# A change to a kernel

A Trainium2 kernel in raw Bass. Each change is traced through the code before it is run; then its result is given, and at the end why.

## The inputs

From the reference program:

~~~python
D_MODEL = 1024
BATCH = 1
SEQ = 1024
DEPTH = 2
GRID_W = 64
CTX_LEN = 256
MIX_W = D_MODEL
N_MIXERS = 4
GROUP_W = MIX_W // N_MIXERS
HEAD_DIM = 64
N_HEADS = GROUP_W // HEAD_DIM
GLA_DK = HEAD_DIM // 2
GLA_QK_W = N_HEADS * GLA_DK
GLA_RANK = 16
GLA_NORMALIZER = 16.0
GLA_CHUNK = 64
MLSTM_CHUNK = 64
CONV_K = 3
SGU_CHUNK = 128
D_FF = 256 * ((8 * D_MODEL // 3 + 255) // 256)
N_EXPERTS = 8
TOP_K = 2
D_FF_EXPERT = 7 * D_MODEL // 2
N_DENSE = (DEPTH + 1) // 2
N_MOE = DEPTH // 2
EPS = 1e-6
IN_SPLITS = (GLA_QK_W, GLA_QK_W, GROUP_W, GROUP_W, 2 * GLA_RANK,
             GROUP_W, GROUP_W, GROUP_W, GROUP_W, 4 * N_HEADS,
             GROUP_W, GROUP_W,
             GROUP_W)
REC_W = 2 * GLA_QK_W + 2 * GROUP_W + 2 * GLA_RANK + 4 * GROUP_W + 4 * N_HEADS
D_IN = REC_W + 3 * GROUP_W
F32 = jnp.float32
kernel_name = 'hybrid_parallel_mixer_dit_block'
_drawn_inputs = setup_inputs
def setup_inputs(seed: int = 0) -> dict:
    key = jax.random.key(seed)
    ks = jax.random.split(key, 25)
    nrm = jax.random.normal
    s = D_MODEL ** -0.5
    fbias = jnp.zeros((DEPTH, 2, 2, N_HEADS), F32).at[:, :, 1, :].set(jnp.linspace(3.0, 6.0, N_HEADS))
    return {
        'x': nrm(ks[0], (BATCH, SEQ, D_MODEL), F32),
        'c': nrm(ks[1], (BATCH, D_MODEL), F32),
        'ctx': nrm(ks[2], (BATCH, CTX_LEN, D_MODEL), F32),
        'c_ctx': nrm(ks[3], (D_MODEL,), F32),
        'w_ada': nrm(ks[4], (DEPTH, D_MODEL, 6 * D_MODEL), F32) * s,
        'b_ada': 0.02 * nrm(ks[5], (DEPTH, 6 * D_MODEL), F32),
        'norm_mix_g': 1.0 + 0.1 * nrm(ks[6], (DEPTH, D_MODEL), F32),
        'norm_ffn_g': 1.0 + 0.1 * nrm(ks[7], (DEPTH, D_MODEL), F32),
        'w_in': nrm(ks[8], (DEPTH, D_MODEL, D_IN), F32) * s,
        'w_out': nrm(ks[9], (DEPTH, MIX_W, D_MODEL), F32) * MIX_W ** -0.5,
        'gla_w_lr': nrm(ks[10], (DEPTH, 2, GLA_RANK, GLA_QK_W), F32) * GLA_RANK ** -0.5,
        'gla_b_lr': 0.1 * nrm(ks[11], (DEPTH, 2, GLA_QK_W), F32),
        'gla_norm_g': 1.0 + 0.1 * nrm(ks[12], (DEPTH, GROUP_W), F32),
        'mlstm_conv': nrm(ks[13], (DEPTH, CONV_K, CONV_K, 2 * GROUP_W), F32) / CONV_K,
        'mlstm_gate_b': fbias + 0.1 * nrm(ks[14], (DEPTH, 2, 2, N_HEADS), F32),
        'sgu_w': nrm(ks[15], (DEPTH, N_HEADS, SGU_CHUNK, SGU_CHUNK), F32) * SGU_CHUNK ** -0.5,
        'sgu_b': 1.0 + 0.1 * nrm(ks[16], (DEPTH, N_HEADS, SGU_CHUNK), F32),
        'ffn_w_gate': nrm(ks[17], (N_DENSE, D_MODEL, D_FF), F32) * s,
        'ffn_w_up': nrm(ks[18], (N_DENSE, D_MODEL, D_FF), F32) * s,
        'ffn_w_down': nrm(ks[19], (N_DENSE, D_FF, D_MODEL), F32) * D_FF ** -0.5,
        'moe_router': nrm(ks[20], (N_MOE, D_MODEL, N_EXPERTS), F32) * s,
        'moe_w_gate': nrm(ks[21], (N_MOE, N_EXPERTS, D_MODEL, D_FF_EXPERT), F32) * s,
        'moe_w_up': nrm(ks[22], (N_MOE, N_EXPERTS, D_MODEL, D_FF_EXPERT), F32) * s,
        'moe_w_down': nrm(ks[23], (N_MOE, N_EXPERTS, D_FF_EXPERT, D_MODEL), F32) * D_FF_EXPERT ** -0.5,
        'final_norm_g': 1.0 + 0.1 * nrm(ks[24], (D_MODEL,), F32),
    }
def setup_inputs(seed=0):
    import zlib
    import numpy as np
    out = dict(_drawn_inputs(seed))
    spreads = {}
    factors = {}
    for name, (base, spread) in spreads.items():
        noise = np.random.default_rng([zlib.crc32(name.encode()), seed]).standard_normal(out[name].shape)
        drawn = base * np.exp(spread * noise) if base else spread * noise
        out[name] = __import__('jax').numpy.asarray(drawn.astype(out[name].dtype))
    for name, factor in factors.items():
        out[name] = (out[name] * factor).astype(out[name].dtype)
    return out
~~~

## The kernel

This version passes the check below. Parts that the changes do not touch are left out, as marked.

~~~python
from contextlib import ExitStack
import concourse.bass as bass
import numpy as np
from concourse import mybir
F32 = mybir.dt.float32
F32R = mybir.dt.float32r
I32 = mybir.dt.int32
U32 = mybir.dt.uint32
ACT = mybir.ActivationFunctionType
ALU = mybir.AluOpType
AX = mybir.AxisListType
P = 128
# ... lines 13 to 15 left out
T = CTX + SEQ
NT = T // P
# ... lines 18 to 21 left out
NH, HD = 4, 64
# ... lines 23 to 25 left out
NE = 8
# ... lines 27 to 43 left out
def constants():
# ... lines 45 to 80 left out
    ch = np.zeros((P, 2, P))
    for h in range(2):
        i = slice(h * HD, (h + 1) * HD)
        ch[i, 0, i] = np.cos(ang)
        ch[i, 1, i] = -np.sin(ang)
# ... lines 86 to 114 left out
    def sem(self, name):
        s = self.sem_stack.enter_context(self.nc.semaphore(f"{self.name}_{name}"))
        self.sems.append(s)
        return s
# ... lines 119 to 134 left out
        self.eng, self.sem, self.n = eng, sem, 0
# ... lines 136 to 141 left out
def bc(ap, n):
    return ap.unsqueeze(2).to_broadcast([ap.shape[0], ap.shape[1], n])
# ... lines 144 to 159 left out
def phase_modulation(nc, io, S):
    NCK = FIRST_CHUNKS
    with Phase(nc, "ada") as ph:
# ... lines 163 to 168 left out
        mod, ps, vec, act = S["mod"], S["ps"], S["vec"], S["act"]
        cond = vec[:, 0:2 * KD].rearrange("p (j k) -> p j k", j=2)
        bias = vec[:, 2 * KD:2 * KD + 96].rearrange("p (l m) -> p l m", l=2)
        with nc.Block() as block:
# ... lines 173 to 201 left out
            def _(act_e):
# ... lines 203 to 207 left out
                for i in range(NCK):
# ... lines 209 to 211 left out
                    nc.scalar.copy(rows[:, i % 2, :], ps[:, i % 2, :]).then_inc(rows_ready, 1)
            @block.vector
            def _(dve):
                dve.wait_ge(small, 16)
                for i in range(NCK):
                    dve.wait_ge(col_done, i + 1)
                    nc.vector.tensor_tensor(mod[:, 0, 4 * i:4 * i + 4, :], ps[:, 4 + i % 2, 0:8].rearrange("p (m j) -> p m j", j=2),
                                            bc(bias[:, 0, 4 * i:4 * i + 4], 2), ALU.add).then_inc(evac, 1)
# ... lines 220 to 224 left out
def phase_norm_project(nc, io, S, l, src, FM, TM, vx, ctx_out):
# ... lines 226 to 258 left out
    with Phase(nc, f"proj{l}") as ph:
# ... lines 260 to 270 left out
        w_hi, split, pdone, tl, ch, cv, silu_done = (ph.sem(n) for n in (
# ... lines 272 to 275 left out
        ps, ones = S["ps"], S["c"]("ones")
# ... lines 277 to 280 left out
        with nc.Block() as block:
# ... lines 282 to 302 left out
            def _(pool):
                nc.gpsimd.memset(vx[:, :, :, HD:HD + 1], 1.0).then_inc(ones_set, 1)
# ... lines 305 to 364 left out
            def _(act):
# ... lines 366 to 387 left out
                for p, (w, i) in enumerate(pieces):
# ... lines 389 to 392 left out
                    nc.scalar.copy(wh[:, p % 2, :], raw[:, p % RAW, :]).then_inc(w_hi, 1)
# ... lines 394 to 413 left out
            def _(dve):
# ... lines 415 to 424 left out
                def scale(g, ks):
# ... lines 426 to 498 left out
def order(direction, j):
    if direction == 0:
        return j
    return NCT - 1 - j if j < NCT else NT - 1 - (j - NCT)
def phase_side(nc, io, S, l, FM, TM, M, ctx_out):
# ... lines 504 to 509 left out
    with Phase(nc, f"side{l}") as ph:
# ... lines 511 to 531 left out
        ld, wsl, zer, zst, ch_d, ch_a = (ph.sem(n) for n in (
            "vectors_loaded", "sgu_loaded", "vectors_zeroed", "stacks_zeroed", "dve_step", "act_step"))
# ... lines 534 to 540 left out
        ps, c = S["ps"], S["c"]
        chan = c("chan")
        mx, tg, dcol, qd, kd, em = M["mx"], M["tg"], M["dcol"], M["qd"], M["kd"], M["em"]
# ... lines 544 to 547 left out
        with nc.Block() as block:
# ... lines 549 to 583 left out
            def _(pe):
# ... lines 585 to 605 left out
                for g in range(NH):
                    x = nc.tensor.transpose(ps[:, 6, g * P:(g + 1) * P], ws[:, g, :], c("ident"))
# ... lines 608 to 635 left out
                for g in range(NH):
                    if g == 3:
                        pe.wait_ge(zout, 1)
                    v0 = 1024 + g * HD
                    nc.tensor.matmul(ps[:, SGU_BANK[g], :].rearrange("p (n c) -> p n c", c=HD), wsT[:, g, :], TM[:, NCT:NT, v0:v0 + HD],
                                     start=True, stop=True).then_inc(mixed, 1)
                if ctx_out:
                    pe.wait_ge(zout, 2)
                    for g in range(NH):
                        v0 = 1024 + g * HD
                        nc.tensor.matmul(ps[:, 1, g * P:(g + 1) * P].rearrange("p (n c) -> p n c", c=HD), wsT[:, g, :], TM[:, 0:NCT, v0:v0 + HD],
# ... lines 647 to 649 left out
                for q in range(NT // 2):
                    if q >= 2:
                        pe.wait_ge(tev, q - 1)
                    for i in range(2):
                        for s, stack in enumerate((sa, sb_)):
                            n = 2 * q + i
                            x = nc.tensor.transpose(ps[:, 2 + q % 2, (2 * i + s) * P:(2 * i + s + 1) * P], stack[:, n * P:(n + 1) * P], c("ident"))
# ... lines 657 to 661 left out
                for j in range(4):
                    x = nc.tensor.matmul(ps[:, 4, j * NT:(j + 1) * NT], selp[0:MG, j, :], dec[:, :], start=True, stop=True)
                x.then_inc(dmm, 1)
            @block.scalar
            def _(act):
                step = Chain(act, ch_a)
                def z_out(half):
                    act.wait_ge(dused, 4 * half + 4)
                    for k in range(2):
                        a = CTX + half * 512
                        nc.scalar.copy(FM[:, 6 + k, a:a + 512], ps[:, 2 * half + k, :]).then_inc(zout, 1)
                for q in range(NY):
                    act.wait_ge(ymm, q + 1)
                    nc.scalar.copy(Y[:, q, :], ps[:, 6 + q % 2, :]).then_inc(yev, 1)
# ... lines 676 to 679 left out
                for d in range(2):
                    for g, (a, n) in enumerate(GROUPS):
                        act.wait_ge(zmin, 3 * d + g + 1)
                        nc.scalar.activation(kd[:, d, a:a + n], ps[:, 3 * d + g, :n], ACT.Abs, bias=blr[:, d:d + 1]).then_inc(zabs, 1)
                step(nc.scalar.activation(le, FM[64:64 + MG, 8, :], ACT.Abs, bias=gb[64:64 + MG, :]))
                act.wait_ge(zabs, 6)
                nc.scalar.activation(kd[:, :, :], kd[:, :, :], ACT.Exp, scale=-1.0)
                step(nc.scalar.activation(le, le, ACT.Exp, scale=-1.0))
                nc.scalar.activation(kd[:, :, :], kd[:, :, :], ACT.Ln, bias=c("one")).then_inc(zln, 1)
                nc.scalar.activation(le, le, ACT.Ln, bias=c("one")[0:MG, :]).then_inc(lln, 1)
                act.wait_ge(tr, 1)
                nc.scalar.copy(wsT[:, :, :], ps[:, 6, :].rearrange("p (g t) -> p g t", t=P)).then_inc(wev, 1)
                z_out(0)
                act.wait_ge(emr, 1)
                nc.scalar.activation(em[:, :, :, :], em[:, :, :, :], ACT.Exp, scale=1.0 / 16).then_inc(exr, 1)
                act.wait_ge(mids, 1)
                for d in range(2):
                    nc.scalar.activation(qd[:, d, :], z[:, d, :], ACT.Exp, scale=1.0 / 16)
                    nc.scalar.activation(kd[:, d, :], z[:, d, :], ACT.Exp, scale=-1.0 / 16).then_inc(qk_exp, 1)
                z_out(1)
                if ctx_out:
                    act.wait_ge(cdone, 1)
                    nc.scalar.copy(FM[:, 6:8, 0:CTX], ps[:, 4, :].rearrange("p (k t) -> p k t", t=CTX)).then_inc(zout, 1)
                act.wait_ge(stk, 1)
                nc.scalar.activation(dec[:, :], dec[:, :], ACT.Exp).then_inc(decr, 1)
                for i, (rows, scale) in enumerate(((sa[64:64 + MG, :], 1.0), (sb_[0:MG, :], -1.0), (sb_[64:64 + MG, :], 1.0))):
                    act.wait_ge(stk, i + 1)
                    nc.scalar.activation(rows, rows, ACT.Exp, scale=scale).then_inc(stx, 1)
                for q in range(NT // 2):
                    act.wait_ge(trd, q + 1)
                    nc.scalar.copy(tg[:, 2 * q:2 * q + 2, :, :, :].rearrange("p n a d h -> p (n a d) h"),
                                   ps[:, 2 + q % 2, :].rearrange("p (m r) -> p m r", r=32)[:, :, 0:NH]).then_inc(tev, 1)
                act.wait_ge(tev, NT // 2)
                act.wait_ge(exr, 1)
            @block.vector
            def _(dve):
# ... lines 716 to 724 left out
                for n in tiles:
                    x = nc.vector.bn_stats(stats[:, n, :], TM[:, n, 1024:1280])
# ... lines 727 to 739 left out
                for n in tiles:
                    nc.vector.tensor_scalar(TM[:, n, 1024:1280], TM[:, n, 1024:1280], mv[:, n, 0:1], rstd[:, n:n + 1],
# ... lines 742 to 744 left out
                step(nc.vector.tensor_tensor(z[:, :, :], z[:, :, :], kd[:, :, :], ALU.subtract))
                for n in range(NT):
                    t = slice(n * P, (n + 1) * P)
                    nc.vector.tensor_tensor_scan(kd[:, 0, t], c("ones"), z[:, 0, t], 0.0, ALU.mult, ALU.add)
                    x = nc.vector.tensor_tensor_scan(kd[:, 1, t][:, ::-1], c("ones"), z[:, 1, t][:, ::-1], 0.0, ALU.mult, ALU.add)
                step(x)
                for d, (mid, end) in enumerate(((63, 127), (64, 0))):
                    et = by_tile(kd[:, d, :])
                    nc.vector.tensor_copy(em[:, d, 0, :], et[:, :, mid])
                    nc.vector.tensor_copy(em[:, d, 1, :], et[:, :, end])
                    x = nc.vector.tensor_tensor(em[:, d, 2, :], et[:, :, end], et[:, :, mid], ALU.subtract)
                step(x)
                for d in range(2):
                    x = nc.vector.tensor_tensor(by_tile(z[:, d, :]), by_tile(kd[:, d, :]), bc(em[:, d, 0, :], P), ALU.subtract)
# ... lines 759 to 772 left out
                both_ways(cum, lambda p0, p1, a, b: one[p0:p1, :].to_broadcast([p1 - p0, b - a]), lf, ALU.mult, ALU.add)
# ... lines 774 to 779 left out
                nc.vector.tensor_copy(mprev[0:32, 1:NT], mlast[0:32, 0:NT - 1])
                nc.vector.tensor_copy(mprev[32:MG, 0:1], mlast[32:MG, 1:2])
                nc.vector.tensor_copy(mprev[32:MG, NT - 1:NT], mlast[32:MG, 0:1])
                step(nc.vector.tensor_copy(mprev[32:MG, NCT:NT - 1], mlast[32:MG, NCT + 1:NT]))
                nc.vector.tensor_tensor(dec[:, :], mprev[:, :], mlast[:, :], ALU.subtract)
                nc.vector.tensor_tensor(by_tile(sa[64:64 + MG, :]), bc(mprev[:, :], P), m3, ALU.subtract).then_inc(stk, 1)
                nc.vector.tensor_tensor(sb_[0:MG, :], cum[:, :], mx[:, :], ALU.add).then_inc(stk, 1)
                nc.vector.tensor_tensor(by_tile(sb_[64:64 + MG, :]), by_tile(g_in), bc(mlast[:, :], P), ALU.subtract).then_inc(stk, 1)
                for d in range(2):
                    dve.wait_ge(qk_exp, d + 1)
                    nc.vector.scalar_tensor_tensor(out=qd[:, d, :], in0=FM[:, 0, :], scalar=32.0 ** -0.5, in1=qd[:, d, :], op0=ALU.mult, op1=ALU.mult)
                    x = nc.vector.tensor_tensor(kd[:, d, :], FM[:, 1, :], kd[:, d, :], ALU.mult)
                dve.wait_ge(wsl, 32)
                for g in range(NH):
                    dve.wait_ge(mixed, g + 1)
                    u = TM[:, NCT:NT, 768 + g * HD:768 + (g + 1) * HD]
                    nc.vector.scalar_tensor_tensor(out=u, in0=ps[:, SGU_BANK[g], :].rearrange("p (n c) -> p n c", c=HD),
                                                   scalar=bs[:, g:g + 1], in1=u, op0=ALU.add, op1=ALU.mult).then_inc(gated, 1)
                if ctx_out:
                    for g in range(NH):
                        dve.wait_ge(mixed, 2 * NH)
                        u = TM[:, 0:NCT, 768 + g * HD:768 + (g + 1) * HD]
                        nc.vector.scalar_tensor_tensor(out=u, in0=ps[:, 1, g * P:(g + 1) * P].rearrange("p (n c) -> p n c", c=HD),
                                                       scalar=bs[:, g:g + 1], in1=u, op0=ALU.add, op1=ALU.mult).then_inc(gated, 1)
                dve.wait_ge(dmm, 1)
                step(nc.vector.tensor_copy(dcol[:, :, :], ps[:, 4, 0:4 * NT].rearrange("p (j n) -> p j n", n=NT)))
                dve.wait_ge(gated, NSG)
def phase_scan(nc, io, S, l, FM, TM, M):
    U = 2 * NT
    with Phase(nc, f"scan{l}") as ph:
        kdt = ph.sb("kdt", [P, 2, P])
        kw = ph.sb("kw", [P, 2, NH, HD])
        sg = ph.sb("sg", [P, 2, NH, P])
        ex = ph.sb("ex", [P, 2, NH, P])
        tmp = ph.sb("tmp", [P, NH, 65])
        num = ph.sb("num", [P, NH, 65])
        den = ph.sb("den", [P, NH])
        dsg = ph.sb("dsg", [P, 2 * P])
        dsm = ph.sb("dsm", [P, 2, 130])
        Sg = ph.sb("Sg", [P, 2, 2 * P])
        Sp = ph.sb("Sp", [P, 2, 2 * P])
# ... lines 821 to 886 stand in the diff
                        nc.tensor.matmul(ps[:, OC, j * 130:(j + 1) * 130], FM[:, mq[j], t], Sm[:, d, j, :], start=True, stop=True)
                    pe.wait_ge(v_sg, u + 1)
                    for h in range(NH):
# ... lines 890 to 926 stand in the diff
                    with nc.allow_non_contiguous_dma(reason="a column set as a vector"):
                        sp.dma_start(cols(S["g2_d"]), S["mod"][:, 1, 40:48, 0]).then_inc(filled, 16)
                for u in range(U):
                    d, n, t = unit(u)
                    if u >= RING:
                        sp.wait_ge(a_ex, u - RING + 1)
                    sp.dma_start(mxr[:, u % RING, :, :], S["mx_d"][4 * d:4 * d + 4, t].unsqueeze(0).to_broadcast([P, NH, P])).then_inc(mld[u % RING], 16)
                if l == 1:
                    sp.wait_ge(filled, 16)
            @block.gpsimd
            def _(pool):
                for u in range(U):
                    d, n, t = unit(u)
                    if u >= 2:
                        pool.wait_ge(pe_sm, u - 1)
                        pool.wait_ge(pe_sg, u - 1)
                    nc.gpsimd.tensor_tensor(qg[:, d, :, :], qd[:, d, t].unsqueeze(1).to_broadcast([P, NH, P]), bc(c("row4"), P), ALU.mult)
                    for j in range(2):
                        x = nc.gpsimd.tensor_tensor(qm[:, d, 2 * j:2 * j + 2, :], FM[:, mq[j], t].unsqueeze(1).to_broadcast([P, 2, P]),
                                                    bc(c("row2"), P), ALU.mult)
                    x.then_inc(g_q, 1)
                    pool.wait_ge(mld[u % RING], 16 * (u // RING + 1))
                    nc.gpsimd.tensor_tensor(mxr[:, u % RING, :, :], mxr[:, u % RING, :, :],
                                            c("negF" if d == 0 else "negB").unsqueeze(1).to_broadcast([P, NH, P]), ALU.add).then_inc(g_mx, 1)
            @block.vector
            def _(dve):
                step = Chain(dve, ch)
                nc.vector.memset(sg[:, :, :, :], 0.0)
                nc.vector.memset(Sg[:, :, :], 0.0)
                nc.vector.memset(Sp[:, :, :], 0.0)
# ... lines 957 to 968 stand in the diff
                    nc.vector.copy_predicated(sg[:, d, :, :], keep[d].bitcast(I32).unsqueeze(1).to_broadcast([P, NH, P]),
                                              ps[:, SG, :].rearrange("p (h t) -> p h t", t=P)).then_inc(v_sg, 1)
# ... lines 971 to 1010 stand in the diff
    first, others = tiles[0], range(tiles[1][0], NT)
    NJ = KD * G
    NCK = ADA_CHUNKS - FIRST_CHUNKS if l == 0 else 0
    AHEAD = 2 if NCK else 0
    jobs, rows_after, columns_after = [], {}, {}
    for i in range(AHEAD):
        jobs += [("rows", i), ("columns", i)]
    for i in range(AHEAD, NCK):
        p = KD + 1 + 2 * (i - AHEAD)
        rows_after[p], columns_after[p + 1] = i, i
    var_after = {KD * (g + 1) + 5: g for g in range(G - 1)}
    for p in range(NJ):
        jobs.append(("product", p))
        if p in rows_after:
            jobs.append(("rows", rows_after[p]))
        if p in columns_after:
            jobs.append(("columns", columns_after[p]))
        if p in var_after:
            jobs.append(("variance", var_after[p]))
    jobs.append(("variance", G - 1))
    TURN_AFTER = (1, 4, 6)
    KINDS = ((6, "fourier"), (4, "gated"), (2, "mlstm"), (0, "gla"))
    with Phase(nc, f"tail{l}") as ph:
        mh = ph.sb("mix_hi", [P, KD, 512], F32R)
        ml = ph.sb("mix_lo", [P, KD, 512], F32R)
        raw2 = ph.sb("w_raw", [P, KD, P])
        wp = ph.sb("w_parts", [P, 2, 2, KD, P], F32R)
        xb = ph.sb("x_odd", [P, KD, 512])
        sq = ph.sb("sq", [P, 2, 512])
        ng = ph.sb("ng", [P, 256])
        ms = ph.sb("ms", [P, NT, NH])
# ... lines 1042 to 1049 left out
        ng_ld, ch, squared, var, sd, sig, sil, gla_gate, mlstm_out, gla_out = (ph.sem(n) for n in (
            "gain_loaded", "dve_step", "gla_squared", "var_ready", "sd_ready", "sigmoid_ready", "silu_ready", "gla_gate_ready", "mlstm_ready", "gla_ready"))
# ... lines 1052 to 1057 left out
        ps, ident, ones = S["ps"], S["c"]("ident"), S["c"]("ones")
        mod, norm, og, om = S["mod"], S["norm"], M["og"], M["om"]
        ogh = og.rearrange("p n (h c) -> p n h c", c=HD)
# ... lines 1061 to 1067 left out
        with nc.Block() as block:
            @block.sync
            def _(sp):
# ... lines 1071 to 1090 left out
                sp.dma_start(ng[:, :], io["gla_norm_g"][l].rearrange("(a n) -> a n", a=1).to_broadcast([P, 256])).then_inc(ng_ld, 16)
# ... lines 1092 to 1113 left out
            def _(pool):
                pool.wait_ge(ng_ld, 16)
                for i, s in enumerate(parts):
                    n = s.stop - s.start
                    pool.wait_ge(sig, i + 1)
                    nc.gpsimd.tensor_tensor(om[:, s, :], om[:, s, :], TM[:, s, 512:768], ALU.mult).then_inc(mlstm_out, 1)
                    pool.wait_ge(sil, i + 1)
                    nc.gpsimd.tensor_tensor(TM[:, s, 256:512], TM[:, s, 256:512], ng[:, :].unsqueeze(1).to_broadcast([P, n, 256]), ALU.mult).then_inc(gla_gate, 1)
# ... lines 1122 to 1132 left out
            def _(pe):
                def turn(g, c):
                    k0, kind = KINDS[c]
                    if g:
                        pe.wait_ge(lo, 4 * (g - 1) + c + 1)
                    part = min(g, 1)
                    if kind == "mlstm":
                        pe.wait_ge(mlstm_out, part + 1)
                    if kind == "gla":
                        pe.wait_ge(gla_out, g + 1)
                    for i, n in enumerate(tiles[g]):
                        for j in range(2):
                            src = {"gated": TM[:, n, 768:1024], "mlstm": om[:, n, :], "gla": og[:, n, :]}[kind][:, j * P:(j + 1) * P]
                            t = nc.tensor.transpose(ps[:, k0 + j, i * P:(i + 1) * P], src, ident)
                    t.then_inc(turned, 1)
                def product(p, bank):
# ... lines 1149 to 1159 left out
                    if g + 1 < G and d in TURN_AFTER:
                        turn(g + 1, TURN_AFTER.index(d) + 1)
                turn(0, 1)
                for j, job in enumerate(jobs):
# ... lines 1164 to 1167 left out
                    if job == ("product", 0):
                        turn(0, 2)
                        turn(0, 3)
# ... lines 1171 to 1183 left out
            def _(act):
                def weights_hi(p):
# ... lines 1186 to 1188 left out
                    nc.scalar.copy(wp[:, p % 2, 0, :, :], raw[p % RAW]).then_inc(w_hi, 1)
                def mix_hi(g):
# ... lines 1191 to 1193 left out
                    for c, (k0, kind) in enumerate(KINDS):
# ... lines 1195 to 1198 left out
                        nc.scalar.copy(mh[:, k0:k0 + 2, :n], src).then_inc(hi, 1)
                def square_gla(i):
                    nc.scalar.activation(TM[:, parts[i], 0:256], og[:, parts[i], :], ACT.Square).then_inc(squared, 1)
                def sigmoid(i):
                    nc.scalar.activation(TM[:, parts[i], 512:768], TM[:, parts[i], 512:768], ACT.Sigmoid).then_inc(sig, 1)
                def silu(i):
                    nc.scalar.activation(TM[:, parts[i], 256:512], TM[:, parts[i], 256:512], ACT.Silu).then_inc(sil, 1)
# ... lines 1206 to 1208 left out
                def read_rows(i):
# ... lines 1210 to 1212 left out
                    nc.scalar.copy(ada_rows[:, :], ps[:, acc["rows", i], :]).then_inc(ada_rr, 1)
# ... lines 1214 to 1248 left out
            def _(dve):
                step = Chain(dve, ch)
# ... lines 1251 to 1259 left out
                def gla_var(i):
                    s = parts[i]
                    dve.wait_ge(squared, i + 1)
                    step(nc.vector.tensor_reduce(ms[:, s, :], TM[:, s, 0:256].rearrange("p n (h c) -> p n h c", c=HD), AX.X, ALU.add))
                    nc.vector.tensor_scalar(ms[:, s, :], ms[:, s, :], 1.0 / HD, EPS, ALU.mult, ALU.add).then_inc(var, 1)
# ... lines 1265 to 1267 left out
                def gla_tiles(g):
# ... lines 1269 to 1271 left out
                    step(nc.vector.tensor_tensor(o, o, bc(ms[:, s, :].rearrange("p n h -> p (n h)"), HD), ALU.mult))
                    nc.vector.tensor_tensor(og[:, s, :], og[:, s, :], TM[:, s, 256:512], ALU.mult).then_inc(gla_out, 1)
                def add_bias(i):
                    m = 4 * (FIRST_CHUNKS + i)
                    dve.wait_ge(ada_col, i + 1)
                    nc.vector.tensor_tensor(mod[:, 0, m:m + 4, :], ps[:, acc["columns", i], 0:8].rearrange("p (m j) -> p m j", j=2),
                                            bc(S["vec"][:, 2 * KD + m:2 * KD + m + 4], 2), ALU.add).then_inc(ada_ev, 1)
# ... lines 1279 to 1333 left out
def phase_ffn_up(nc, io, S, hh, hl):
    NC = DFF // P
    with Phase(nc, "up") as ph:
# ... lines 1337 to 1354 left out
        ps = S["ps"]
        srcs = [io[n][0].rearrange("(k p) n -> p k n", p=P) for n in ("ffn_w_gate", "ffn_w_up")]
        with nc.Block() as block:
# ... lines 1358 to 1423 left out
            def _(act):
                for s in range(2):
                    act.sem_inc(st[s], 16)
                def weights_hi(i, s):
                    act.wait_ge(wl[s], i * 32 + 32)
                    act.wait_ge(wused, i * 2 + (s + 1))
                    nc.scalar.copy(wh[:, s, :, :, :], wst[:, s, :, :, :]).then_inc(hi, 1)
# ... lines 1431 to 1458 left out
                def ada_rows_read(i):
                    act.wait_ge(ada_mm, i * 1 + 2)
                    nc.scalar.copy(ada_rows[:, :], ps[:, 6, :]).then_inc(ada_rr, 1)
# ... lines 1462 to 1482 left out
            def _(dve):
# ... lines 1484 to 1489 left out
                def scale(g):
# ... lines 1491 to 1521 left out
                def ada_add(i):
                    dve.wait_ge(ada_col, i * 1 + 1)
                    nc.vector.tensor_tensor(S["mod"][:, 1, bass.ds(i * 4, 4), :], ps[:, 7, 0:8].rearrange("p (m j) -> p m j", j=2),
                                            bc(S["vec"][:, bass.ds(i * 4 + (2 * KD + 48), 4)], 2), ALU.add).then_inc(ada_ev, 1)
# ... lines 1526 to 1549 left out
def phase_ffn_down(nc, io, S):
# ... lines 1551 to 1553 left out
    with Phase(nc, "down") as ph:
# ... lines 1555 to 1564 left out
        ps, mod = S["ps"], S["mod"]
        with nc.Block() as block:
# ... lines 1567 to 1602 left out
            def _(act):
                for c, (g, f) in enumerate(chunks):
# ... lines 1605 to 1613 left out
                    nc.scalar.copy(ah[:, s, :n], ast[:, c % RING, :n]).then_inc(hi, 1)
# ... lines 1615 to 1632 left out
def phase_moe(nc, io, S, R, l):
# ... lines 1634 to 1639 left out
    with Phase(nc, "moe") as ph:
# ... lines 1641 to 1667 left out
        rld, rzero, lgd, lgr, lg, ch, sel_ready, pre, dif, exr, slots, tabled, rtr, rv, sc = (ph.sem(n) for n in (
# ... lines 1669 to 1672 left out
        ps, c, ident, ones = S["ps"], S["c"], S["c"]("ident"), S["c"]("ones")
# ... lines 1674 to 1708 left out
        with nc.Block() as block:
            @block.sync
            def _(sp):
# ... lines 1712 to 1730 left out
                with sp.Fori(0, NUNIT) as b:
# ... lines 1732 to 1736 left out
                    following = sp.value_load(R["expert"][0:1, bass.ds(b + 1, 1)], min_val=0, max_val=NE - 1)
# ... lines 1738 to 1847 left out
                    def step(q, at, chunk):
                        pe.wait_ge(split, chunk + (RING + gu_chunk(q, 0) + 1))
                        gate_up(q, 0, 0, KD // 2)
                        pe.wait_ge(split, chunk + (RING + gu_chunk(q, 1) + 1))
                        gate_up(q, 0, KD // 2, KD - 1)
                        with pe.If(second):
                            gate_up(q, 0, KD - 1, KD)
                            if q == 0:
                                pe.wait_ge(xlr, b * 4 + 4)
                            pe.wait_ge(alr, at + (q + 1))
                            gate_up(q, 1, 0, KD).then_inc(gud, 1)
                            if q >= 1:
                                turn_product(q - 1, at, 2)
                            if q >= 2:
                                down(q - 2, at, chunk, 2)
                        with pe.Else():
                            gate_up(q, 0, KD - 1, KD).then_inc(gud, 1)
                            if q >= 1:
                                turn_product(q - 1, at, 1)
                            if q >= 2:
                                down(q - 2, at, chunk, 1)
# ... lines 1869 to 1891 left out
            def _(act):
# ... lines 1893 to 1897 left out
                def gate_up_hi(b, q, j):
# ... lines 1899 to 1901 left out
                    nc.scalar.copy(guh[:, q % 2, 4 * j:4 * j + 4, :], wst[:, slot(n), :].rearrange("p (k n) -> p k n", k=4)).then_inc(hi, 1)
# ... lines 1903 to 1907 left out
                def token_rows(n):
                    act.wait_ge(rtr, n + 1)
                    nc.scalar.copy(trow[:, n, :], ps[:, 4 + 2 * (n % 2):6 + 2 * (n % 2), :].rearrange("p b t -> p (b t)")).then_inc(rv, 1)
                def logit_copy(g):
                    act.wait_ge(lgd, g + 1)
                    nc.scalar.copy(lgt[:, g * 512:(g + 1) * 512], ps[:, LPART + g, :]).then_inc(lgr, 1)
# ... lines 1914 to 1928 left out
                with act.Fori(0, NUNIT) as b:
                    def down_hi(q):
# ... lines 1931 to 1933 left out
                        nc.scalar.copy(dnh[:, q % 2, :, :], wst[:, slot(n), :].rearrange("p (k n) -> p k n", k=2)).then_inc(hi, 1)
# ... lines 1935 to 1939 left out
                    def product_hi(q):
                        act.wait_ge(tr, b * NP + (q + 3))
                        act.wait_ge(dnd, b * NP + (q + 1))
                        nc.scalar.copy(ah[:, q % 2, :, :, :], ps[:, 2 * (q % 2) + 1, :].rearrange("p (i c t) -> p i c t", i=2, c=2)).then_inc(ahr, 1)
# ... lines 1944 to 1966 left out
                    nc.scalar.copy(y[:, :, :], ps[:, Y0:Y0 + 4, :].rearrange("p (i b) t -> p i (b t)", i=2)).then_inc(yev, 1)
                    nc.scalar.activation(warm[:, :], S["c"]("one"), ACT.Silu)
            @block.vector
            def _(dve):
# ... lines 1971 to 1985 left out
                def scale(g):
# ... lines 1987 to 2054 left out
                nc.vector.tensor_tensor(places, lane.unsqueeze(1).to_broadcast([P, 2 * NX, P]), bc(lane_of, P), ALU.is_equal).then_inc(hot_ready, 1)
# ... lines 2056 to 2108 left out
def phase_final(nc, io, S, R):
    NX = SEQ // P
    with Phase(nc, "fin") as ph:
# ... lines 2112 to 2118 left out
        g2_ld, fg_ld, tr, ch, first, xr, va, sr, od = (ph.sem(n) for n in (
# ... lines 2120 to 2123 left out
        ps, ident = S["ps"], S["c"]("ident")
        with nc.Block() as block:
# ... lines 2126 to 2151 left out
            def _(act):
                act.dma_start(g2[:, :], S["g2_d"].rearrange("(a n) -> a n", a=1).to_broadcast([P, D])).then_inc(g2_ld, 16)
                act.dma_start(fg[:, :], io["final_norm_g"].rearrange("(a n) -> a n", a=1).to_broadcast([P, D])).then_inc(fg_ld, 16)
                def weigh(n):
                    act.wait_ge(gl[n], 32)
                    nc.scalar.activation(y[:, n, 0, :], y[:, n, 0, :], ACT.Copy, scale=R["gate"][:, 0, n:n + 1]).then_inc(first, 1)
# ... lines 2158 to 2195 left out
def build(nc, io):
    S = {name: nc.dram_tensor(name, shape, F32, kind="Internal").ap() for name, shape in
         (("xT_d", (P, KD, T)), ("xs_d", (SEQ, D)), ("mx_d", (2 * NH, T)), ("ys_d", (NUNIT * UNIT, D)), ("g2_d", (D,)), ("a_d", (P, DFF // P, T)))}
    with ExitStack() as top:
        def sb(stack, name, shape, dt=F32):
            return stack.enter_context(nc.sbuf_tensor(name, shape, dt))
        S["ps"] = top.enter_context(nc.psum_tensor("ps", [P, 8, 512], F32))
# ... lines 2203 to 2209 left out
        R = {"slot": sb(top, "slot", [P, 2, SEQ // P], I32), "gate": sb(top, "gate", [P, 2, SEQ // P]),
             "expert": sb(top, "expert", [P, NUNIT + 1], I32), "second": sb(top, "second", [P, NUNIT], I32)}
        phase_modulation(nc, io, S)
        for l in range(2):
            ctx_out = l == 0
            groups = GROUPS if ctx_out else GROUPS[1:]
            with ExitStack() as lay:
                FM = sb(lay, f"FM{l}", [P, 9, T])
                TM = sb(lay, f"TM{l}", [P, NT, 1280])
                with ExitStack() as mid:
                    M = {"vx": sb(mid, f"vx{l}", [P, NT, NH, 65])}
                    phase_norm_project(nc, io, S, l, io["xT"] if l == 0 else S["xT_d"], FM, TM, M["vx"], ctx_out)
                    M["qd"] = sb(mid, f"qd{l}", [P, 2, T])
                    M["kd"] = sb(mid, f"kd{l}", [P, 2, T])
                    M["em"] = sb(mid, f"em{l}", [P, 2, 3, NT])
# ... lines 2225 to 2290 left out
~~~

## The check

Each version is built for the chip and then run in the instruction-level simulator with its race detector on. The run must end, and the outputs must be finite and agree with the reference within bounds. A version can fail by a data race, a semaphore race, a deadlock, NaN or inf, wrong values, a read of memory that it has not written, or a refusal by the build. The simulator fills memory that was never written with NaN and refuses most reads of bytes that still belong to an earlier tile.

## Change 1, to the kernel above

~~~diff
--- before.py
+++ after.py
@@ -821,66 +821,60 @@
         Sm = ph.sb("Sm", [P, 2, 2, 130])
         pe_tr, pe_sg, pe_sm, pe_og, pe_om, pe_u = (ph.sem(n) for n in (
             "transposed", "gla_scores_done", "mlstm_scores_done", "gla_out_done", "mlstm_out_done", "updates_done"))
-        a_kdt, a_ex = ph.sem("kdt_ready"), ph.sem("ex_ready")
+        a_kdt, a_ex, a_og, a_sp = (ph.sem(n) for n in ("kdt_ready", "ex_ready", "gla_out_kept", "scaled_state_ready"))
         g_q, g_mx = ph.sem("masked_q_ready"), ph.sem("max_rows_masked")
         RING = 4
         mxr = ph.sb("max_rows", [P, RING, NH, P])
         mld = [ph.sem(f"max_rows_loaded{s}") for s in range(RING)]
         qg = ph.sb("qg", [P, 2, NH, P])
         qm = ph.sb("qm", [P, 2, NH, P])
-        v_init, v_kw, v_sg, v_w, v_og, v_om, v_st, ch = (ph.sem(n) for n in (
-            "states_zero", "kw_ready", "gla_weights_ready", "mlstm_weights_ready", "gla_out_read", "mlstm_out_read", "states_ready", "dve_step"))
+        v_init, v_kw, v_sg, v_w, v_og, v_om, v_up, v_g, v_st, ch = (ph.sem(n) for n in (
+            "states_zero", "kw_ready", "gla_weights_ready", "mlstm_weights_ready", "gla_out_added", "mlstm_out_read",
+            "updates_read", "gla_state_ready", "states_ready", "dve_step"))
         if l == 1:
             filled = ph.sem("gate_stored")
         ps, c = S["ps"], S["c"]
         tg, dcol, qd, kd, em, vx, og, om = (M[k] for k in ("tg", "dcol", "qd", "kd", "em", "vx", "og", "om"))
-        TR, SG, OG, KT, UM, SM, OI, OC = range(8)
+        TR, SG, OG, UG, UM, SM, OI, OC = range(8)
         mq, mk = (2, 3), (4, 5)
         def unit(u):
             d = u % 2
             n = order(d, u // 2)
             return d, n, slice(n * P, (n + 1) * P)
+        fresh = [unit(u)[1] not in [unit(w)[1] for w in range(u)] for u in range(U)]
         with nc.Block() as block:
             @block.tensor
             def _(pe):
-                def turn(u):
+                def scores(u):
                     d, n, t = unit(u)
                     if u >= 1:
                         pe.wait_ge(a_kdt, u)
                         pe.wait_ge(v_kw, u)
-                    if u >= 2:
-                        pe.wait_ge(v_st, u - 1)
-                    nc.tensor.transpose(ps[:, KT, 0:P], kd[:, d, t], c("ident"))
+                    nc.tensor.transpose(ps[:, TR, 2 * P:3 * P], kd[:, d, t], c("ident"))
                     for j in range(2):
                         x = nc.tensor.transpose(ps[:, TR, j * P:(j + 1) * P], FM[:, mk[j], t], c("ident"))
                     x.then_inc(pe_tr, 1)
-                def mlstm_scores(u):
-                    d, n, t = unit(u)
+                    pe.wait_ge(g_q, u + 1)
+                    if u >= 1:
+                        pe.wait_ge(v_sg, u)
+                    nc.tensor.matmul(ps[:, SG, :], kd[:, d, t], qg[:, d, :, :].rearrange("p a b -> p (a b)"),
+                                     start=True, stop=True).then_inc(pe_sg, 1)
                     if u >= 1:
                         pe.wait_ge(v_w, u)
-                    pe.wait_ge(g_q, u + 1)
                     for j in range(2):
                         x = nc.tensor.matmul(ps[:, SM, j * 256:(j + 1) * 256], FM[:, mk[j], t],
                                              qm[:, d, 2 * j:2 * j + 2, :].rearrange("p a b -> p (a b)"), start=True, stop=True)
                     x.then_inc(pe_sm, 1)
-                def gla_scores(u):
+                def outputs(u):
                     d, n, t = unit(u)
                     if u >= 1:
-                        pe.wait_ge(v_sg, u)
-                    pe.wait_ge(g_q, u + 1)
-                    nc.tensor.matmul(ps[:, SG, :], kd[:, d, t], qg[:, d, :, :].rearrange("p a b -> p (a b)"),
-                                     start=True, stop=True).then_inc(pe_sg, 1)
-                turn(0)
-                mlstm_scores(0)
-                gla_scores(0)
-                for u in range(U):
-                    d, n, t = unit(u)
-                    following = u + 1 < U
-                    pe.wait_ge(v_init, 1)
-                    if u >= 1:
-                        pe.wait_ge(v_og, u)
+                        if fresh[u - 1]:
+                            pe.wait_ge(a_og, sum(fresh[:u]))
+                        else:
+                            pe.wait_ge(v_og, u - sum(fresh[:u]))
                         pe.wait_ge(v_om, u)
                     if u >= 2:
+                        pe.wait_ge(a_sp, u - 1)
                         pe.wait_ge(v_st, u - 1)
                     nc.tensor.matmul(ps[:, OG, 0:256], qd[:, d, t], Sp[:, d, :], start=True, stop=False, skip_group_check=True)
                     for j in range(2):
@@ -890,37 +884,62 @@
                         x = nc.tensor.matmul(ps[:, OG, h * HD:(h + 1) * HD], sg[:, d, h, :], TM[:, n, h * HD:(h + 1) * HD],
                                              start=False, stop=(h == NH - 1), skip_group_check=True)
                     x.then_inc(pe_og, 1)
-                    if following:
-                        turn(u + 1)
                     pe.wait_ge(v_w, u + 1)
                     for h in range(NH):
                         x = nc.tensor.matmul(ps[:, OI, h * 65:(h + 1) * 65], ex[:, d, h, :], vx[:, n, h, :], start=True, stop=True)
                     x.then_inc(pe_om, 1)
-                    if following:
-                        mlstm_scores(u + 1)
-                        gla_scores(u + 1)
+                def updates(u):
+                    d, n, t = unit(u)
                     if u >= 1:
-                        pe.wait_ge(v_st, u)
-                    pe.wait_ge(a_kdt, u + 2 if following else u + 1)
-                    nc.tensor.matmul(ps[:, KT, 256:512], kdt[:, d, :], TM[:, n, 0:256], start=True, stop=True)
+                        pe.wait_ge(v_up, u)
+                    pe.wait_ge(a_kdt, u + 1)
+                    nc.tensor.matmul(ps[:, UG, 0:256], kdt[:, d, :], TM[:, n, 0:256], start=True, stop=True)
                     pe.wait_ge(v_kw, u + 1)
                     for j in range(2):
                         x = nc.tensor.matmul(ps[:, UM, j * 130:(j + 1) * 130], kw[:, d, 2 * j:2 * j + 2, :].rearrange("p a b -> p (a b)"),
                                              vx[:, n, 2 * j:2 * j + 2, :].rearrange("p a b -> p (a b)"), start=True, stop=True)
                     x.then_inc(pe_u, 1)
+                scores(0)
+                pe.wait_ge(v_init, 1)
+                for u in range(U):
+                    if u + 1 < U:
+                        scores(u + 1)
+                    outputs(u)
+                    updates(u)
             @block.scalar
             def _(act):
-                for u in range(U):
+                def decays(u):
                     d, n, t = unit(u)
                     if u >= 2:
-                        act.wait_ge(pe_u, u - 1)
-                    act.wait_ge(pe_tr, u + 1)
-                    nc.scalar.copy(kdt[:, d, :], ps[:, KT, 0:P]).then_inc(a_kdt, 1)
+                        act.wait_ge(pe_om, u - 1)
                     act.wait_ge(g_mx, u + 1)
                     for h in range(NH):
                         x = nc.scalar.activation(ex[:, d, h, :], mxr[:, u % RING, h, :], ACT.Exp,
                                                  bias=tg[:, n, 0, d, h:h + 1], scale=-1.0)
                     x.then_inc(a_ex, 1)
+                def keys(u):
+                    d, n, t = unit(u)
+                    if u >= 2:
+                        act.wait_ge(pe_u, u - 1)
+                    act.wait_ge(pe_tr, u + 1)
+                    nc.scalar.copy(kdt[:, d, :], ps[:, TR, 2 * P:3 * P]).then_inc(a_kdt, 1)
+                keys(0)
+                decays(0)
+                decays(1)
+                keys(1)
+                for u in range(U):
+                    d, n, t = unit(u)
+                    if fresh[u]:
+                        act.wait_ge(pe_og, u + 1)
+                        nc.scalar.copy(og[:, n, :], ps[:, OG, 0:256]).then_inc(a_og, 1)
+                    if u + 2 < U:
+                        decays(u + 2)
+                        keys(u + 2)
+                    if u + 2 < U:
+                        act.wait_ge(v_g, u + 1)
+                        nn = order(d, u // 2 + 1)
+                        act.wait_ge(pe_og, u + 1)
+                        nc.scalar.activation(Sp[:, d, :], Sg[:, d, :], ACT.Copy, scale=em[:, d, 0, nn:nn + 1]).then_inc(a_sp, 1)
             @block.sync
             def _(sp):
                 if l == 1:
@@ -957,12 +976,11 @@
                 nc.vector.memset(Sm[:, :, :, :], 0.0).then_inc(v_init, 1)
                 dve.wait_ge(v_init, 1)
                 keep = [c("keepF"), c("keepB")]
-                written = set()
-                for u in range(U):
+                def weights(u):
                     d, n, t = unit(u)
+                    dve.wait_ge(a_kdt, u + 1)
                     if u >= 2:
                         dve.wait_ge(pe_u, u - 1)
-                    dve.wait_ge(pe_tr, u + 1)
                     nc.vector.tensor_tensor(kw[:, d, :, :], ps[:, TR, 0:2 * P].rearrange("p (h c) -> p h c", c=HD),
                                             bc(tg[:, n, 3, d, :], HD), ALU.mult).then_inc(v_kw, 1)
                     dve.wait_ge(pe_sg, u + 1)
@@ -971,40 +989,45 @@
                     dve.wait_ge(a_ex, u + 1)
                     dve.wait_ge(pe_sm, u + 1)
                     nc.vector.tensor_tensor(ex[:, d, :, :], ex[:, d, :, :], ps[:, SM, :].rearrange("p (h t) -> p h t", t=P), ALU.mult).then_inc(v_w, 1)
-                    dve.wait_ge(pe_og, u + 1)
-                    if n in written:
-                        nc.vector.tensor_tensor(og[:, n, :], og[:, n, :], ps[:, OG, 0:256], ALU.add).then_inc(v_og, 1)
-                    else:
-                        nc.vector.tensor_copy(og[:, n, :], ps[:, OG, 0:256]).then_inc(v_og, 1)
+                weights(0)
+                for u in range(U):
+                    d, n, t = unit(u)
+                    if u + 1 < U:
+                        weights(u + 1)
                     dve.wait_ge(pe_om, u + 1)
                     step(nc.vector.tensor_tensor(tmp[:, :, :], ps[:, OC, 0:260].rearrange("p (h c) -> p h c", c=65),
                                                  bc(tg[:, n, 1, d, :], 65), ALU.mult))
                     nc.vector.tensor_tensor(num[:, :, :], tmp[:, :, :], ps[:, OI, 0:260].rearrange("p (h c) -> p h c", c=65),
                                             ALU.add).then_inc(v_om, 1)
+                    if not fresh[u]:
+                        dve.wait_ge(pe_og, u + 1)
+                        dve.wait_ge(a_og, sum(fresh))
+                        nc.vector.tensor_tensor(og[:, n, :], og[:, n, :], ps[:, OG, 0:256], ALU.add).then_inc(v_og, 1)
                     dve.wait_ge(v_om, u + 1)
                     step(nc.vector.scalar_tensor_tensor(out=den[:, :], in0=num[:, :, 64], scalar=-1.0, in1=num[:, :, 64],
                                                         op0=ALU.mult, op1=ALU.max))
                     step(nc.vector.tensor_tensor(den[:, :], den[:, :], tg[:, n, 2, d, :], ALU.max))
                     step(nc.vector.reciprocal(den[:, :], den[:, :]))
                     on = om[:, n, :].rearrange("p (h c) -> p h c", c=HD)
-                    if n in written:
+                    if fresh[u]:
+                        nc.vector.tensor_tensor(on, num[:, :, 0:HD], bc(den[:, :], HD), ALU.mult)
+                    else:
                         step(nc.vector.tensor_tensor(tmp[:, :, 0:HD], num[:, :, 0:HD], bc(den[:, :], HD), ALU.mult))
                         nc.vector.tensor_tensor(on, on, tmp[:, :, 0:HD], ALU.add)
-                    else:
-                        nc.vector.tensor_tensor(on, num[:, :, 0:HD], bc(den[:, :], HD), ALU.mult)
-                    written.add(n)
                     dve.wait_ge(pe_u, u + 1)
-                    nc.vector.scalar_tensor_tensor(out=dsg[:, :], in0=ps[:, KT, 256:512], scalar=em[:, d, 2, n:n + 1], in1=c("blockg"),
+                    if u >= 1:
+                        dve.wait_ge(v_st, u)
+                    nc.vector.scalar_tensor_tensor(out=dsg[:, :], in0=ps[:, UG, 0:256], scalar=em[:, d, 2, n:n + 1], in1=c("blockg"),
                                                    op0=ALU.mult, op1=ALU.mult)
                     nc.vector.tensor_tensor(dsm[:, :, :], ps[:, UM, 0:260].rearrange("p (a b) -> p a b", b=130),
-                                            c("blockm").unsqueeze(1).to_broadcast([P, 2, 130]), ALU.mult)
+                                            c("blockm").unsqueeze(1).to_broadcast([P, 2, 130]), ALU.mult).then_inc(v_up, 1)
                     step(nc.vector.tensor_tensor(Sm[:, d, :, :], Sm[:, d, :, :], bc(dcol[:, 2 * d:2 * d + 2, n], 130), ALU.mult))
-                    step(nc.vector.scalar_tensor_tensor(out=Sg[:, d, :], in0=Sg[:, d, :], scalar=em[:, d, 1, n:n + 1], in1=dsg[:, :],
-                                                        op0=ALU.mult, op1=ALU.add))
-                    nc.vector.tensor_tensor(Sm[:, d, :, :], Sm[:, d, :, :], dsm[:, :, :], ALU.add)
-                    nn = order(d, min(u // 2 + 1, NT - 1))
-                    nc.vector.tensor_scalar(Sp[:, d, :], Sg[:, d, :], em[:, d, 0, nn:nn + 1], None, ALU.mult).then_inc(v_st, 1)
-                    dve.wait_ge(v_st, u + 1)
+                    if u >= 2:
+                        dve.wait_ge(a_sp, u - 1)
+                    nc.vector.scalar_tensor_tensor(out=Sg[:, d, :], in0=Sg[:, d, :], scalar=em[:, d, 1, n:n + 1], in1=dsg[:, :],
+                                                   op0=ALU.mult, op1=ALU.add).then_inc(v_g, 1)
+                    nc.vector.tensor_tensor(Sm[:, d, :, :], Sm[:, d, :, :], dsm[:, :, :], ALU.add).then_inc(v_st, 1)
+                dve.wait_ge(v_st, U)
 def phase_mix_project(nc, io, S, l, FM, TM, M, ctx_out, groups):
     G, RAW = len(groups), 3
     tiles = [range(t0 // P, (t0 + n) // P) for t0, n in groups]
~~~

### Trace

1. The diff in order.
 - Semaphores `a_og`, `a_sp`, `v_up` and `v_g` are added. Bank `KT` becomes `UG`, and the `kd` transpose moves to `TR[2P:3P]`. A list `fresh` is added.
 - PE is split into `scores`, `outputs` and `updates`, and `scores(u + 1)` now goes ahead of `outputs(u)`.
 - ACT gets `decays` and `keys`, the first copy into `og` (`a_og`), and the scaling of `Sg` into `Sp` (`a_sp`).
 - DVE gets `weights(u)` run one unit ahead, `og` accumulation only for non-fresh units, a wait on `a_og`, and new increments `v_up`, `v_g` and `v_st`.

2. Sizes. `GRID` plays no part. The reference has CTX_LEN 256 and SEQ 1024, so `T` = 1280 and `NT` = 10. The SGU code views 128 columns of bank 1 as `(n c)` with c = 64 against `TM[:, 0:NCT, ...]`, so `NCT` = 2. `U` = 20.

3. `fresh` by hand. `order(0, j)` = j. `order(1, j)` = 1, 0, then 9, 8, ... 2.
 - Units: u0 n0, u1 n1, u2 n1, u3 n0, u4 n2, u5 n9, u6 n3, u7 n8, u8 n4, u9 n7, u10 n5, u11 n6, u12 n6, ... u19 n2.
 - Fresh are u0, u1 and u4 to u11, ten in all. Non-fresh are u2, u3 and u12 to u19. `sum(fresh)` = 10.

4. Bank TR. Can ACT's read of `TR[2P:3P]` and DVE's read of `TR[0:2P]` collide? The Trainium skill's PSUM page says two engines reading one bank and quadrant at once raise a collision. `weights` opens with `dve.wait_ge(a_kdt, u + 1)`, and `a_kdt` is on the ACT copy, so DVE reads only afterwards. PE's next transposes wait for `a_kdt >= u` and `v_kw >= u`. Closed.

5. SG and SM. `scores(u)` waits for `v_sg >= u` before SG and `v_w >= u` before SM, each being DVE's read of unit u-1. Pool's overwrite of `qg` and `qm` keeps its waits on `pe_sm` and `pe_sg` at u-1. Ordered.

6. Buffers `ex`, `kdt`, `kw`, `sg`, two slots by d.
 - `decays(u)` waits `pe_om >= u-1`, the last read of `ex[d]` by unit u-2.
 - `keys(u)` waits `pe_u >= u-1` for `kdt[d]`.
 - `weights(u)` waits `pe_u >= u-1`, which follows PE's reads of `kw[d]` and `sg[d]` in unit u-2. The TensorE page states that matmuls complete in program order. All hold.

7. States. Does ACT write `Sp[d]` while PE reads it?
 - ACT at u waits `pe_og >= u+1`; the reading matmul stands before that increment. PE reads the new value in `outputs(u+2)` after `a_sp >= u+1`. Good.
 - `Sg[d]` is rewritten by DVE at u only after `a_sp >= u-1`, which is ACT's read in trip u-2.
 - The initial memsets reach PE through `v_init`, and reach ACT through `v_g`, which follows DVE's own `v_init` wait.
 - `Sm[d]` is changed after `pe_u >= u+1`, past PE's OC reads, and read again after `v_st >= u-1`.

8. UG and UM. `updates(u)` waits `v_up >= u`, put on the `dsm` instruction that follows the `dsg` one on the same queue. `dsg` and `dsm` are overwritten only after `v_st >= u`, behind their last reads. Fine.

9. OG bank and `og`. PE before `outputs(u)`: for u1 `a_og >= 1`, for u2 `a_og >= 2`, for u3 `v_og >= 3 - 2 = 1`, for u4 `v_og >= 2`. These match one reader per unit. The ACT increments number ten in total: values 1 and 2 after u0 and u1, then 3 to 10 after u4 to u11.

10. DVE's accumulation of a non-fresh unit: `dve.wait_ge(pe_og, u + 1)` and `dve.wait_ge(a_og, sum(fresh))`. The bound is the total over the whole list, 10, and not a prefix. Is it reachable at the first non-fresh unit, u2?

11. Start-up to that point.
 - ACT: `keys(0)` (`pe_tr` 1), `decays(0)`, `decays(1)`, `keys(1)` needs `pe_tr` 2. PE `scores(1)` needs `a_kdt` 1 and `v_kw` 1, both produced by `keys(0)` and `weights(0)`. Runs.
 - PE: `outputs(0)`, `updates(0)`. ACT trip 0 copies `og`, `a_og` = 1. `keys(2)` needs `pe_tr` 3, from `scores(2)`, whose waits on ACT and DVE are `a_kdt` 2, `v_kw` 2, `v_sg` 2 and `v_w` 2, given by `keys(1)` and `weights(1)`. DVE trip 0 gives `v_om` 1, `v_g` 1 and `v_st` 1, and ACT gives `a_sp` 1.
 - PE `outputs(1)` and `updates(1)`; ACT trip 1 gives `a_og` = 2; DVE trip 1 gives `v_om`, `v_up`, `v_g` and `v_st` = 2.

12. Trip 2.
 - PE `scores(3)`, `outputs(2)` (`a_og` 2, `v_om` 2, `a_sp` 1, `v_st` 1 all met), `updates(2)`. `pe_og` = 3.
 - DVE `weights(3)` passes, `v_om` = 3 is issued, then `a_og >= 10` with `a_og` = 2. DVE stops before its first `v_og` increment and before `v_g` 3.
 - PE goes on: `scores(4)` has `a_kdt` 4, `v_kw` 4, `v_sg` 4 and `v_w` 4. `outputs(3)` then waits `v_og >= 1` and stops.
 - ACT trip 2: not fresh, so no `a_og`. `decays(4)` and `keys(4)` pass, then `act.wait_ge(v_g, 3)` stops it.

13. Can anything else raise `a_og`? Its only increment is the ACT copy in fresh trips, the next being trip 4. ACT is held in trip 2 by `v_g` 3, which DVE issues after the stopped wait. PE is held by `v_og` 1, also behind it. Pool and sync touch none of these. The cycle is closed on every schedule: DVE needs ACT's trip 11, and ACT needs DVE's trip 2.

14. Weighing. No unordered access was found in trips 0 to 2, no new SBUF space is taken, and the operand kinds (ACT copy from PSUM, ACT Copy with a per-partition scale) are legal. The one fault is the full-list count at u = 2, met in the first layer's scan. The forecast is a deadlock.

Verdict before the run: it deadlocks (chance of passing: 2 in 100).

### Result

The version deadlocked.

~~~text
DeadlockException: Deadlock detected!
simulate(): machine quiescent with 11 timeline(s) still parked — deadlock:
  Core 0: ACT waits for DVE, DVE waits for ACT.
  The program has branches, so an instruction said to be still to come may never run.
  Core 0: ACT is stuck at I-3839 (EventSemaphore, just before kernel.py:942): scan0_gla_state_ready (Sem200) is 2 and must be >= 3. DVE I-4313 (TensorScalarPtr, kernel.py:1027) would add 1, but comes 11 instructions after I-4295, where DVE is stuck; 17 more instructions would add to it.
  Core 0: DVE is stuck at I-4295 (TensorTensor, kernel.py:1005): scan0_gla_out_kept (Sem185) is 2 and must be >= 10. ACT I-3854 (TensorCopy, kernel.py:934) would add 1, but comes 11 instructions after I-3839, where ACT is stuck; 7 more instructions would add to it.
  Core 0: SP is stuck at I-4054 (DMACopy, kernel.py:952): scan0_ex_ready (Sem184) is 5 and must be >= 6. ACT I-3846 (Activation, kernel.py:917) would add 1, but comes 6 instructions after I-3839, wher
~~~

## Trying a fix

Steps 10, 12 and 13 found this fault. DVE's `scan0_gla_out_kept` 2, needing 10, is `a_og` against `sum(fresh)` at u = 2; ACT's `scan0_gla_state_ready` 2, needing 3, is `v_g` in trip 2. SP's `scan0_ex_ready` 5, needing 6, follows from ACT; its entry is cut off.

~~~diff
--- before.py
+++ after.py
@@ -1002,5 +1002,5 @@
                     if not fresh[u]:
                         dve.wait_ge(pe_og, u + 1)
-                        dve.wait_ge(a_og, sum(fresh))
+                        dve.wait_ge(a_og, sum(fresh[:u]))
                         nc.vector.tensor_tensor(og[:, n, :], og[:, n, :], ps[:, OG, 0:256], ALU.add).then_inc(v_og, 1)
                     dve.wait_ge(v_om, u + 1)
~~~

The bound becomes 2 at u2 and u3 and 10 from u12 on. ACT reaches each count before it needs anything from the waiting DVE trip. The first copy into `og[:, n, :]` always lies in that prefix, so the accumulation stays ordered. Later `a_og` increments follow the counted ones on ACT, so they do not race. PE's waits already use prefixes. The remaining risk is a fault in trips 3 to 19 that the deadlock hid; the recount of `a_sp`, `v_st` and `v_up` shows none. Chance of passing: 90 in 100.

The patched version passed the check.

The pass confirms that the deadlock is gone and no second fault shows in simulation; the patched version was not run on a chip. The patch cures the fault and gives up no part of the change. The prefix exceeds the tile's own copy at u3 (2 against 1) and at later units such as u19 (10 against 3), but DVE already holds those counts from u2 and u12, where they are exact. No other printed wait needs mending.

## Why change 1 failed

The rule comes from the code: a counting wait may ask only for increments that the producer can reach without anything this consumer issues after the wait. The earlier kernel needed no wait between engines from the first copy to the add, because DVE did both.

A chip would hang too (not run). The Trainium skill's page on debugging hangs lists unsatisfiable semaphore waits as a cause.

The trace in hindsight. The forecast of a deadlock was right, and steps 10 to 13 decided it. The message's `scan0_ex_ready` value of 5 fits step 12, where `decays(4)` passes, and one increment plus 7 more fits the eight copies of u4 to u11. Step 2 rests partly on left-out lines, since the constants are not printed, but the SGU view and the message's counts support 10 tiles. The pass of the patched version agrees with steps 4 to 9 in the simulator, and settles nothing about the chip.

To carry over. When a first write moves to another engine and the accumulating reader gains a counting wait, compute the bound at each reader, the earliest first, and check that the producer can reach it without anything that reader has yet to issue.
